# A change to a kernel

A Trainium2 kernel in raw Bass. Each change is traced through the code before it is run; then its result is given, and at the end why.

## The inputs

From the reference program:

~~~python
D_MODEL = 1024
BATCH = 1
SEQ = 512
DEPTH = 2
N_EVEN = (DEPTH + 1) // 2
N_ODD = DEPTH // 2
ALPHA = (2 * DEPTH) ** 0.25
BETA = (8 * DEPTH) ** -0.25
LN_EPS = 1e-5
SC_WIDTH = D_MODEL
SC_KERNEL = 3
SSM_INNER = D_MODEL
SSM_HEADDIM = 64
SSM_HEADS = SSM_INNER // SSM_HEADDIM
SSM_GROUPS = 2
SSM_STATE = 128
SSM_CONV = 4
SSM_CHUNK = 128
SSM_XBC = SSM_INNER + 2 * SSM_GROUPS * SSM_STATE
MIX0_IN = 3 * SC_WIDTH + SSM_INNER + SSM_XBC + SSM_HEADS
MIX0_OUT = SC_WIDTH + SSM_INNER
FOX_HEADS = 16
FOX_HEADDIM = D_MODEL // FOX_HEADS
FOX_WIDTH = FOX_HEADS * FOX_HEADDIM
FOX_IN = 3 * FOX_WIDTH + FOX_HEADS
FOX_BLOCK = 128
D_FF = 2816
FFN_KERNEL = 3
N_MIXERS = 2
N_ATTN_LAYERS = (DEPTH + N_MIXERS - 1) // N_MIXERS
N_GMLP_LAYERS = DEPTH // N_MIXERS
HEAD_DIM = 64
N_HEADS = D_MODEL // HEAD_DIM
N_KV_HEADS = N_HEADS // 4
KV_GROUP = N_HEADS // N_KV_HEADS
Q_WIDTH = N_HEADS * HEAD_DIM
KV_WIDTH = N_KV_HEADS * HEAD_DIM
QKV_WIDTH = Q_WIDTH + 2 * KV_WIDTH
GRID_W = 64
def setup_inputs(seed=0):
    out = dict(first_inputs(seed))
    for name, value in second_inputs(seed + 1).items():
        if name != "x":
            out[name + "_2"] = value
    return out
def setup_inputs(seed=0):
    import zlib
    import numpy as np
    out = dict(_drawn_inputs(seed))
    spreads = {}
    factors = {'ssm_conv_b': 8.0,
     'ssm_d': 3.624,
     'ssm_norm_g': 8.0,
     'ffn_conv_b': 8.0,
     'norm1_g_2': 3.237,
     'attn_q_norm_g_2': 8.0,
     'attn_k_norm_g_2': 8.0,
     'gmlp_b_in_2': 8.0,
     'gmlp_ln_g_2': 5.559,
     'gmlp_ln_b_2': 44.852,
     'gmlp_b_s_2': 5.918}
    for name, (base, spread) in spreads.items():
        noise = np.random.default_rng([zlib.crc32(name.encode()), seed]).standard_normal(out[name].shape)
        drawn = base * np.exp(spread * noise) if base else spread * noise
        out[name] = __import__('jax').numpy.asarray(drawn.astype(out[name].dtype))
    for name, factor in factors.items():
        out[name] = (out[name] * factor).astype(out[name].dtype)
    return out
~~~

## The kernel

This version passes the check below. Parts that the changes do not touch are left out, as marked.

~~~python
from contextlib import ExitStack
import numpy as np
import concourse.bass as bass
from concourse import mybir
F32 = mybir.dt.float32
F32R = mybir.dt.float32r
ALU = mybir.AluOpType
ACT = mybir.ActivationFunctionType
AX = mybir.AxisListType
P = 128
T = 512
NT = T // P
D = 1024
KD = D // P
# ... lines 15 to 20 left out
HD = 64
# ... lines 22 to 44 left out
U0 = {}
_n = 0
for _name, _k in UNITS:
    U0[_name] = _n
    _n += _k
TOTAL_UNITS = _n
NUNITS = dict(UNITS)
END = {k: U0[k] + NUNITS[k] for k in U0}
# ... lines 53 to 59 left out
K_BUILDS, Q_FIRST, Q1_STEPS = 4, 2, 20
EARLY = 2
# ... lines 62 to 100 left out
def build(nc, a, out):
    with ExitStack() as ctx:
        build_in(ctx, nc, a, out)
def build_in(ctx, nc, a, out):
# ... lines 105 to 122 left out
    xhi = take("xhi", [P, KD, T], F32R)
    xlo = take("xlo", [P, KD, T], F32R)
# ... lines 125 to 159 left out
    eps_ln = take("eps_ln", [P, 2])
    warm = take("warm", [P, 8])
    rowst = take("rowst", [P, 3, 64])
    ps = ctx.enter_context(nc.psum_tensor("ps", [P, 8, 512], F32))
# ... lines 164 to 208 left out
    kT = arena("kT", [P, 4, T], 16)
    oT2 = arena("oT2", [P, KD, T], 24)
    qr = arena("qr", [P, NT, 16, HD], 40)
    kr = arena("kr", [P, NT, 4, 2, HD], 56)
    q1raw = arena("q1raw", [P, NT, T], 64)
# ... lines 214 to 216 left out
    gcs = arena("gcs", [P, 2, NT, 2, HD], 80)
    sqb = actmem("sqb", [P, NT, T], 0)
    qn = actmem("qn", [P, T], 8)
    ra = actmem("ra", [P, T], 10)
    rb = actmem("rb", [P, T], 12)
    hsum = actmem("hsum", [P, 3, NT, 8], 14)
# ... lines 223 to 240 left out
    unit_done = sem("unit_done")
# ... lines 242 to 271 left out
    at_s, at_max, at_exp, at_rinv, at_tp, at_pt_a, at_pt_d, at_pv, at_r, at_o = (
# ... lines 273 to 275 left out
    q_sq, q_sum, q_std, q_step, v_ev, q1_copied, q1_sq, q1_step, bd_tp, bd_ev_a, bd_ev_d, qkg_in, q_tab = (
        sem(n) for n in ("q_sq", "q_sum", "q_std", "q_step", "v_ev", "q1_copied", "q1_sq", "q1_step", "build_tp",
                         "build_ev_act", "build_ev_dve", "qkg_in", "q_tab"))
# ... lines 279 to 289 left out
    blocks = [[("scw", a["sc_conv_w"][0].rearrange("k (c p) -> (k c) p", p=P), 24),
# ... lines 291 to 370 left out
    def sp_params(sp):
# ... lines 372 to 374 left out
        for i, name in enumerate(("ssm_dt_bias", "ssm_a_log", "ssm_d", "fox_b_f")):
            sp.dma_start(small[:, i], a[name].to_broadcast([P, 16])).then_inc(small_in, 16)
# ... lines 377 to 454 left out
    def _(pool):
# ... lines 456 to 458 left out
        def rope_q1():
            n = 0
            def step(ins):
                nonlocal n
                ins.then_inc(q1_step, 1)
                n += 1
            heads8 = lambda x: x.rearrange("p (h d) -> p h d", d=HD)
            pair = lambda x: x.rearrange("p (h d e) -> p h d e", d=HD // 2, e=2)
            for t in range(NT):
                pool.wait_ge(q1_copied, t + 1)
                pool.tensor_tensor(sqb[:, t], q1raw[:, t], q1raw[:, t], ALU.mult).then_inc(q1_sq, 1)
            pool.wait_ge(q_sum, 15)
            for t in range(NT):
                tabs = gcs[:, 0, t, 1].rearrange("p (d e) -> p d e", e=2)
# ... lines 473 to 498 left out
    def act_whi(act, start, e, j):
# ... lines 500 to 503 left out
        if not isinstance(u, int):
            act.wait_ge(unit_done, e + (start - RING + 1))
        elif u >= RING:
            act.wait_ge(unit_done, u - RING + 1)
        act.activation(whi[:, s], raw[:, s], ACT.Copy).then_inc(w_hi, 1)
# ... lines 509 to 516 left out
    def act_table(act):
        act.wait_ge(consts_in, 32)
        act.wait_ge(tab_tp, 1)
        act.activation(tab[:, 0:4 * P], ps[:, 0, :], ACT.Copy).then_inc(tab_ready, 1)
        act.wait_ge(tab_tp, 2)
        act.activation(tab[:, 4 * P:6 * P], ps[:, 1, 0:2 * P], ACT.Copy).then_inc(tab_ready, 1)
        act.wait_ge(small_in, 16 * 5)
        act.activation(wf_hi_t[:], wf_raw[:], ACT.Copy).then_inc(wf_hi, 1)
# ... lines 525 to 531 left out
    def act_xbc(act):
        S = U0["xbc"]
        def tap(e, j):
            if not isinstance(e, int) or e:
                act_whi(act, S + AHEAD, e, j)
            act.wait_ge(unit_done, e + (S + 1))
# ... lines 538 to 554 left out
    def act_narrow(act, q):
        act.wait_ge(narrow_mm, q + 1)
        act.activation(narrow[0:16], ps[0:16, 1], ACT.Copy).then_inc(narrow_ev, 1)
    def act_soft_exp(act, s_dve, s_act):
        act.wait_ge(s_dve, 3)
        act.activation(sm[:, 3], sm[:, 2], ACT.Exp, scale=-1.0).then_inc(s_act, 1)
# ... lines 561 to 563 left out
    def act_fv(act):
        S = U0["fv"]
        for e in range(8):
            act_whi(act, S + AHEAD, e, e % RING)
            if e == 6:
                act.activation(ident_r[:], ident, ACT.Copy).then_inc(mask_ready, 1)
                act.activation(cmask_r[:], cmask, ACT.Copy).then_inc(mask_ready, 1)
    def act_z(act):
        S = U0["z"]
        def silu(h):
            act.wait_ge(unit_done, S + 4 * h + 4)
            for t in range(NT):
                act.activation(zs[:, t, h * HALF:(h + 1) * HALF], ps[:, 4 * (1 - h) + t], ACT.Silu).then_inc(z_done, 1)
        for e in range(8):
# ... lines 578 to 582 left out
            if e == 3:
                act_soft_log(act, dts, dta)
                act.wait_ge(small_in, 16 * 5)
                act.activation(sm[:, 8, 0], small[:, 1], ACT.Exp).then_inc(dta, 1)
# ... lines 587 to 589 left out
    def act_mix(act):
        S = U0["scp"]
        for v in range(MIX):
            act_whi(act, S + AHEAD, v, v % 4)
            if v < 16 and v % 2:
                i, b = v // 4, v % 4 // 2
                act.wait_ge(unit_done, S + v + 1)
                if i:
                    act.wait_ge(sc_step, 8 * i + 4 * b - 6)
                act.activation(hb[:, b], ps[:, bank_f(v)], ACT.Copy).then_inc(sc_h, 1)
# ... lines 600 to 603 left out
    def act_ssd_at(act, v):
        if v in TOK_AT:
            for g in range(4 * v, 4 * v + 4, 2):
                t, r = divmod(g, 3)
                act.wait_ge(tok_tp, g + 1)
                if r < 2:
                    act.activation(xs_tok[:, t, r * HALF:(r + 1) * HALF], ps[:, g % 4], ACT.Copy).then_inc(tok_ev_a, 1)
                else:
                    act.activation(b_tok[:, t], ps[:, g % 4, 0:256], ACT.Copy).then_inc(tok_ev_a, 1)
        if v == CUMS_AT:
            act.wait_ge(dts, 15)
            act.activation(sm[:, 12], sm[:, 15], ACT.Exp).then_inc(dta, 1)
            act.activation(sm[:, 13], sm[:, 11], ACT.Exp).then_inc(dta, 1)
            act.activation(sm[:, 14], ps[:, 0, 64:128].rearrange("p (c h) -> p c h", c=NT), ACT.Exp).then_inc(dta, 1)
        if v in R_AT:
# ... lines 619 to 627 left out
            for g in range(2):
                m = mbuf[:, 8 * g:8 * g + 8]
                act.wait_ge(ssd_d, 16 * c + 8 * g + 8)
                act.activation(m, m, ACT.Exp, scale=-1.0).then_inc(ssd_e, 1)
# ... lines 632 to 637 left out
    def act_out0_head(act, split, step):
        act.wait_ge(scb_done, 8)
        act.wait_ge(gt_sq, 8)
        act.activation(mv[:], sumsq[:], ACT.Sqrt, scale=1.0 / HALF, bias=eps_ln[:, 0:1]).then_inc(gt_std, 1)
        step(2, 2, 0, 0)
        step(3, 3, 0, 0)
        for k in range(KD):
            act.wait_ge(gt_tp, k + 1)
            act.activation(ya_yb[:, 8 + k], ps[:, 4 + k % 4], ACT.Copy, scale=col("normg", k)).then_inc(gt_ev, 1)
        act.wait_ge(gt_ev, 8)
    def act_first_splits(act, src):
        for m in range(2):
            act.activation(ahi[:, m], src[:, 2 * m:2 * m + 2], ACT.Copy).then_inc(a_hi, 1)
    def act_jit(act, name, src, after_h0=None, last=False, head=None):
        H, S, A = PAIRS[name], U0[name], A0[name]
        def split(m0, e, j, k0):
            k = k0 + e
            x = src[:, 2 * k:2 * k + 2] if isinstance(k, int) else src[:, bass.ds(e * 2 + 2 * k0, 2)]
            act.activation(ahi[:, (m0 + j) % 2], x, ACT.Copy).then_inc(a_hi, 1)
        def step(m0, k0, e, j, whi_too=True):
            if whi_too:
                act_whi(act, S + m0 + 1, e, j)
            act.wait_ge(unit_done, e + (S + m0 - 1))
            split(m0, e, j, k0)
        first = 2
        if head:
            head(act, split, step)
            first = 4
# ... lines 666 to 682 left out
    def load_gb(act, dst, g_ap, b_ap):
        act.dma_start(dst[:, 0], g_ap.to_broadcast([P, D])).then_inc(gb_in, 16)
        act.dma_start(dst[:, 1], b_ap.to_broadcast([P, D])).then_inc(gb_in, 16)
    def act_ln_std(act, r, t):
        act.wait_ge(aggr_done, NT * r + t + 1)
        act.activation(std[:, t:t + 1], mv[:, t, 1:2], ACT.Sqrt, bias=eps_ln[:, 0:1]).then_inc(std_done, 1)
# ... lines 689 to 696 left out
    def act_ffn(act, L):
        S, FA, FD = U0[f"up{L}"], 66 * L, 110 * L
        for lo, hi, ada in FFN_PARTS:
            if lo == 10:
                act_first_splits(act, hid_ff)
            with act.Fori(lo, hi) as i:
                for b in range(2):
                    pr = i * 2 + b
                    act_whi(act, S + AHEAD, i * RING + 2 * b, 2 * b)
                    act.wait_ge(unit_done, i * RING + (S + 2 * b + 1))
# ... lines 707 to 716 left out
                    act.wait_ge(unit_done, i * RING + (S + 2 * b + 2))
# ... lines 718 to 723 left out
    def act_fox_qk(act):
        S = U0["fqk"]
        for e in range(16):
            dst, scale = (qhi, HD ** -0.5) if e < 8 else (khi, 1.0)
            act_whi(act, S + AHEAD, e, e % RING)
            act.wait_ge(unit_done, S + e + 1)
            act.activation(dst[:, e % 8], ps[:, bank_f(e)], ACT.Copy, scale=scale).then_inc(fqk_hi, 1)
# ... lines 731 to 736 left out
    def act_attn(act, A, ptb, causal, hook=None, build=None):
        B, G = 64 * A, 32 * A
        def p_out(w):
# ... lines 740 to 746 left out
            act.activation(ptb[:, z, 0:N], ps[:, TBANK, 0:N], ACT.Copy).then_inc(at_pt_a, 1)
# ... lines 748 to 770 left out
    def act_rms_tail(act, s, r, name, early):
# ... lines 772 to 774 left out
        for t in range(NT):
            if t == 2 and early:
# ... lines 777 to 782 left out
    def act_double_tail(act, r, name):
        def square(t):
# ... lines 785 to 789 left out
            act_rms_std(act, 0, t, 1.0 / D, eps_ln[:, 1:2])
        def norm(t, h):
            c = slice(h * HALF, (h + 1) * HALF)
            act.wait_ge(rms_rstd, t + 1)
            act.activation(nrm[:, t, c], xres[:, t, c], ACT.Copy, scale=rstd2[:, t:t + 1]).then_inc(nrm_done, 1)
# ... lines 795 to 810 left out
    def act_qkv(act):
        S = U0["qkv"]
        act.dma_start(cs[:], a["cs"].rearrange("(t p) a d -> p t a d", p=P)).then_inc(qkg_in, 16)
        act.dma_start(qkg[:, 0], a["attn_q_norm_g_2"].to_broadcast([P, HD])).then_inc(qkg_in, 16)
        act.dma_start(qkg[:, 1], a["attn_k_norm_g_2"].to_broadcast([P, HD])).then_inc(qkg_in, 16)
        for e in range(13):
            if e < 12:
                act_whi(act, S + AHEAD, e, e % 4)
            if e in (4, 8):
                hh = e // 4 - 1
                b0, nh = (4, 4) if hh == 0 else (0, 8)
                act.wait_ge(unit_done, S + e)
                if hh:
                    act.wait_ge(q_sum, 5)
                for t in range(NT):
                    act.activation(sqb[:, t, 0:nh * HD], ps[:, b0 + t, 0:nh * HD], ACT.Square).then_inc(q_sq, 1)
                if hh == 0:
                    for t in range(NT):
                        act.activation(v2[:, t], ps[:, b0 + t, 256:512], ACT.Copy).then_inc(v_ev, 1)
# ... lines 830 to 841 stand in the diff
    def act_build_at(act, g):
        p = g // 4 + 1
        if g % 4 == 0 and Q_FIRST <= p < 8:
            act.wait_ge(bd_tp, K_BUILDS + p + 1)
            act.activation(qT[:, p], ps[:, RBANK], ACT.Copy, scale=HD ** -0.5).then_inc(bd_ev_a, 1)
    def act_gate(act, s):
        act.wait_ge(gate_out, 64)
        act.dma_start(gate[:], gate_rows[s:s + 1].to_broadcast([P, D])).then_inc(gate_in, 16)
    def act_mlp(act, L):
        S = U0[f"mu{L}"]
        def unit(e, j):
            act_whi(act, S + AHEAD, e, j)
            act.wait_ge(unit_done, e + (S + 1))
# ... lines 855 to 866 left out
    def act_gv(act):
        S = U0["gv"]
        def load_bias(hh):
            if hh >= 2:
                act.wait_ge(gv_add, 4 * (hh - 1))
            c0 = GM_HALF + hh * HALF
            act.dma_start(bb[:, hh % 2], a["gmlp_b_in_2"][:, c0:c0 + HALF].to_broadcast([P, HALF])
                          ).then_inc(bb_in[hh % 2], 16)
        load_bias(0)
        load_bias(1)
        act.dma_start(bs_b[:], a["gmlp_b_s_2"][0].rearrange("g p -> (g p)").unsqueeze(0).to_broadcast([P, GM_GROUPS * P])
                      .rearrange("q (g p) -> q g p", g=GM_GROUPS)).then_inc(bs_in, 16)
        for e in range(25):
            if e < 24:
                act_whi(act, S + AHEAD, e, e % 4)
            if e == 2:
                for b in range(4):
                    act.wait_ge(ws_tp, b + 1)
                    act.activation(wsT[:, 4 * b:4 * b + 4], ps[:, b], ACT.Copy).then_inc(ws_ev, 1)
            if e == 3:
                for b in range(4):
                    act.wait_ge(rs_mm, b + 1)
                    act.activation(rs_b[:, 4 * b:4 * b + 4], ps[:, b], ACT.Copy).then_inc(rs_ev, 1)
            if e and e % 4 == 0:
                hh = e // 4 - 1
                for t in range(NT):
                    act.wait_ge(gv_add, 4 * hh + t + 1)
                    v = vg_part(t, 4 * hh, 4 * hh + 4)
                    act.activation(v, v, ACT.Gelu).then_inc(gv_gelu, 1)
                if hh + 2 < 6:
                    load_bias(hh + 2)
        act.wait_ge(gv_aggr, 4)
        act.activation(std[:], mv[:, :, 1], ACT.Sqrt, bias=eps_ln[:, 1:2]).then_inc(gv_std, 1)
    def act_gu(act):
        S = U0["gu"]
        for e in range(NGM):
            act_whi(act, S + AHEAD, e, e % 4)
            act.wait_ge(unit_done, S + e + 1)
# ... lines 905 to 918 left out
    def gate_head(s):
        def head(act, split, step):
# ... lines 921 to 930 left out
            act.wait_ge(unit_done, U0[("o", "md0", "go", "md1")[s]])
# ... lines 932 to 934 left out
    def _(act):
# ... lines 936 to 952 left out
        act.activation(wf_hi_t[:], wf_raw[:], ACT.Copy).then_inc(wf_hi, 1)
        act_fox_qk(act)
        act_fv(act)
        def beside_fox(g):
            if g == EARLY:
                act.wait_ge(unit_done, END["fv"])
                for t in range(2):
                    act.activation(vtok[:, t, HALF:], ps[:, 4 + t], ACT.Copy).then_inc(fv_ev_a, 1)
# ... lines 961 to 969 left out
        act_jit(act, "fo", oT1, head=fo_head)
        act_ln_tail(act, 2, "fo", a["ln_mix_g"][1:2], a["ln_mix_b"][1:2])
        act_xt(act, 3, lambda k: col("lnm1g", k), lambda k: col("lnm1b", k))
        act_ffn(act, 1)
        act_jit(act, "dn1", hid_ff, head=ffn_head(1))
        act_double_tail(act, 3, "dn1")
        norm_scale = lambda s: (lambda k: nscale[:, s, k:k + 1])
        norm_shift = lambda s: (lambda k: modc[:, s // 2, 24 * (s % 2) + k:24 * (s % 2) + k + 1])
        act_xt(act, 4, norm_scale(0), norm_shift(0))
# ... lines 979 to 984 stand in the diff
                act.wait_ge(at_o, 12)
                act_first_splits(act, oT2)
        act_attn(act, 1, ptb2, False, hook=beside, build=lambda g: act_build_at(act, g))
        for s, (name, src) in enumerate((("o", oT2), ("md0", hid_mlp), ("go", vg), ("md1", hid_mlp))):
            if name == "md0":
                act_mlp(act, 0)
            if name == "go":
                act_gv(act)
                act_gu(act)
# ... lines 994 to 998 left out
            if name == "md1":
                act_jit(act, name, src, last=True, head=gate_head(s))
            else:
                act_jit(act, name, src, after_h0=lambda: squares(0), head=gate_head(s))
                act_rms_tail(act, s + 1, r, name, early=name != "md0")
# ... lines 1004 to 1008 left out
    def dve_x_first(dve):
        for k in range(KD):
            dve.wait_ge(xt_tp, k + 1)
            dve.tensor_copy(xhi[:, k], ps[:, k % 4]).then_inc(xt_hi, 1)
            dve.wait_ge(xt_hi, k + 1)
            dve.tensor_tensor(xlo[:, k], ps[:, k % 4], xhi[:, k].bitcast(F32), ALU.subtract).then_inc(xt_lo, 1)
    def dve_xt(dve, q, resid=None):
        for k in range(KD):
            dve.wait_ge(xt_ev, KD * (q - 1) + k + 1)
            dve.tensor_copy(xhi[:, k], xf[:, k % 2]).then_inc(xt_hi, 1)
            dve.wait_ge(xt_hi, KD * q + k + 1)
            dve.tensor_tensor(xlo[:, k], xf[:, k % 2], xhi[:, k].bitcast(F32), ALU.subtract).then_inc(xt_lo, 1)
            if resid is not None:
                dve_resid(dve, resid, k)
    def dve_xbc(dve):
        with dve.Fori(0, 3) as i:
            for j in range(4):
                c, src = cv0[:, j % 2], ps[:, bank_f(j)]
                dve.wait_ge(xbc_aff, i * 4 + (j + 1))
                for k in range(3):
# ... lines 1029 to 1031 left out
                    dve.scalar_tensor_tensor(c[:, d:], src[:, :T - d], col("ssmw", i * 4 + (12 * (2 - k) + j)), c[:, d:],
                                             ALU.mult, ALU.add).then_inc(xbc_conv, 1)
    def dve_soft(dve, s_dve, s_act, base_mm, bias, positive, dst, beside=None):
        n = [0]
        def step(ins):
            ins.then_inc(s_dve, 1)
            n[0] += 1
            dve.wait_ge(s_dve, n[0])
        dve.wait_ge(f_mm, base_mm)
        step(dve.tensor_tensor(sm[:, 0], ps[:, 0, 0:64].rearrange("p (c h) -> p c h", c=NT),
                               bias.unsqueeze(1).to_broadcast([P, NT, 16]), ALU.add))
# ... lines 1043 to 1076 left out
    def dve_mix(dve):
        S = U0["scp"]
        for v in range(MIX):
# ... lines 1080 to 1085 left out
            if v >= 16:
# ... lines 1087 to 1089 left out
                dve.wait_ge(unit_done, S + v + 1)
# ... lines 1091 to 1095 left out
    def dve_ssd_at(dve, v):
# ... lines 1097 to 1124 left out
        if v in CB_AT:
            c = CB_AT.index(v)
            dve.wait_ge(ssd_cb, c + 1)
            dve.tensor_tensor(cbm[:], ps[:, 0, 0:256].rearrange("p (g t) -> p g t", g=2),
                              tri.unsqueeze(1).to_broadcast([P, 2, P]), ALU.mult).then_inc(ssd_cbm, 1)
# ... lines 1130 to 1134 left out
            for g in range(2):
                m = mbuf[:, 8 * g:8 * g + 8]
                dve.wait_ge(ssd_e, 2 * c + g + 1)
                dve.tensor_tensor(m, m, cbm[:, g].unsqueeze(1).to_broadcast([P, 8, P]), ALU.mult).then_inc(ssd_m, 1)
        if v in OFF_IN_AT[1:]:
            c = OFF_IN_AT.index(v)
            dve.wait_ge(ssd_y, 4 * c)
            dve.tensor_tensor(xs_tok[:, c], xs_tok[:, c], y_off[:], ALU.add).then_inc(ssd_y, 1)
# ... lines 1143 to 1145 left out
        if v in Y_AT:
# ... lines 1147 to 1149 left out
            if c < NT - 1:
# ... lines 1151 to 1153 left out
                else:
                    dve.wait_ge(ssd_prev, 2 * c)
                    dve.tensor_tensor(prev[:], st, prev[:], ALU.add).then_inc(ssd_prev, 1)
            dve.wait_ge(ssd_y, 4 * c + 1)
            dve.tensor_tensor(y, ps[:, 0:2].rearrange("p b n -> p (b n)"), y, ALU.add).then_inc(ssd_y, 1)
# ... lines 1159 to 1170 left out
    def dve_first_splits(dve, name, src):
        for m in range(2):
            dve.wait_ge(a_hi, A0[name] + m + 1)
            dve.tensor_tensor(alo[:, m], src[:, 2 * m:2 * m + 2], ahi[:, m].bitcast(F32), ALU.subtract).then_inc(a_lo, 1)
    def dve_jit(dve, name, src, after_h0, head=None, head_at=2, done=0):
        H, A = PAIRS[name], A0[name]
        def step(m0, k0, e, j):
            dve.wait_ge(a_hi, e + (A + m0 + 1))
            x = src[:, 2 * (k0 + e):2 * (k0 + e) + 2] if isinstance(e, int) else src[:, bass.ds(e * 2 + 2 * k0, 2)]
            s = (m0 + j) % 2
            dve.tensor_tensor(alo[:, s], x, ahi[:, s].bitcast(F32), ALU.subtract).then_inc(a_lo, 1)
        first = done
        if head:
# ... lines 1184 to 1186 left out
            first = head_at
# ... lines 1188 to 1192 left out
    def wait_tile(eng, r, name, t):
        if t < NT - 1:
            eng.wait_ge(tile_done, 3 * r + t + 1)
        else:
            eng.wait_ge(unit_done, END[name])
    def dve_ln_tile(dve, r, h, t):
        x = xres[:, t, h * HALF:(h + 1) * HALF]
        n = 8 * r + 4 * h + t + 1
        dve.scalar_tensor_tensor(x, x, ALPHA, ps[:, 4 * h + t], ALU.mult, ALU.add).then_inc(res_add, 1)
        dve.wait_ge(res_add, n)
        dve.bn_stats(stats[:, t, h], x).then_inc(stat_done, 1)
    def dve_ln_half0(dve, r, name):
        dve.wait_ge(unit_done, U0[name] + PAIRS[name])
# ... lines 1206 to 1255 left out
    def dve_resid(dve, r, k):
        def scale(t):
            dve.tensor_tensor(xres[:, t], nrm[:, t], gb[:, 0], ALU.mult).then_inc(res_mul, 1)
        def shift(t):
            dve.wait_ge(res_mul, 4 * r + t + 1)
            dve.tensor_tensor(xres[:, t], xres[:, t], gb[:, 1], ALU.add).then_inc(res_done, 1)
# ... lines 1262 to 1276 left out
    def dve_ffn(dve, L):
        FA, FD = 66 * L, 110 * L
        accf = acc[:].rearrange("p m n -> p (m n)")
        for lo, hi, ada in FFN_PARTS:
            if lo == 10:
                dve_first_splits(dve, f"dn{L}", hid_ff)
            with dve.Fori(lo, hi) as i:
                for b in range(2):
                    pr = i * 2 + b
                    for z, (x, half, w) in enumerate(((gt, 2 * b, "g"), (ut, 2 * b + 1, "u"))):
                        dve.wait_ge(ff_act, i * 6 + (FA + 3 * b + 1 + z))
                        for k in range(2):
# ... lines 1289 to 1291 left out
                            dve.scalar_tensor_tensor(x[:, b, d:], ps[:, bank_f(half), :T - d], col(f"cw{L}_{1 - k}{w}", pr),
                                                     x[:, b, d:], ALU.mult, ALU.add).then_inc(ff_dve, 1)
# ... lines 1294 to 1308 left out
    def dve_mod(dve, L):
        for b in range(12):
            dve.wait_ge(mod_tp, 12 * L + b + 1)
            dve.tensor_reduce(modc[:, L, 4 * b:4 * b + 4], ps[:, 4 + b % 4].rearrange("p (m n) -> p m n", n=P), AX.X,
                              ALU.add).then_inc(mod_sum, 1)
# ... lines 1314 to 1335 left out
    def dve_fv(dve, h, tiles):
        dve.wait_ge(unit_done, U0["fv"] + 4 * h + 4)
        for t in tiles:
            dve.tensor_copy(vtok[:, t, h * HALF:(h + 1) * HALF], ps[:, 4 * h + t]).then_inc(fv_ev, 1)
    def dve_attn(dve, A, oT, ptb, causal, hook=None):
# ... lines 1341 to 1347 left out
        for g in range(32 + LAG):
            if hook:
                hook(g)
            if g < 32:
                N = (QT[g % 4] + 1) * P if causal else T
                dve.wait_ge(at_s, G + g + 1)
# ... lines 1354 to 1363 left out
            if g % 4 == 1 and g > 4:
# ... lines 1365 to 1370 left out
                dve.tensor_copy(rdup[:].rearrange("p i (b d) -> p (i b) d", d=HD),
                                rowst[:, 2, 8 * pr:8 * pr + 8].unsqueeze(2).to_broadcast([P, 8, HD])).then_inc(at_rinv, 1)
# ... lines 1373 to 1375 left out
    def dve_gated_tile(dve, s, h, t):
# ... lines 1377 to 1379 left out
        dve.tensor_tensor(xres[:, t, c], part, xres[:, t, c], ALU.add).then_inc(res_add, 1)
    def dve_gated_half0(dve, s, name):
        dve.wait_ge(unit_done, U0[name] + PAIRS[name])
# ... lines 1383 to 1385 left out
    def dve_rms_tail(dve, s, name):
# ... lines 1387 to 1394 left out
        dve.tensor_scalar(mv[:, :, 1], sumsq[:, :, 0], 1.0 / D, EPS, ALU.mult, ALU.add).then_inc(half_sq, 1)
# ... lines 1396 to 1411 left out
    def dve_qkv(dve):
# ... lines 1413 to 1415 left out
        for z in range(2):
            g2 = qkg[:, z].rearrange("p (d e) -> p d e", e=2)
            dve.tensor_tensor(gcs[:, z, :, 0], cs[:, :, 0], qkg[:, z].unsqueeze(1).to_broadcast([P, NT, HD]), ALU.mult
                              ).then_inc(q_tab, 1)
            for e in range(2):
                sin = lambda x: x.rearrange("p t (d e) -> p t d e", e=2)[:, :, :, e]
                dve.tensor_tensor(sin(gcs[:, z, :, 1]), sin(cs[:, :, 1]),
                                  g2[:, :, 1 - e].unsqueeze(1).to_broadcast([P, NT, HD // 2]), ALU.mult).then_inc(q_tab, 1)
        dve.wait_ge(q_tab, 6)
# ... lines 1425 to 1461 stand in the diff
            dve.tensor_scalar(qT[:, p], ps[:, 2 + p], HD ** -0.5, None, ALU.mult).then_inc(bd_ev_d, 1)
    def dve_q1_sums(dve):
        for t in range(NT):
            dve.wait_ge(q1_sq, t + 1)
            dve.tensor_reduce(hsum[:, 0, t], sqb[:, t].rearrange("p (h d) -> p h d", d=HD), AX.X, ALU.add
                              ).then_inc(q_sum, 1)
    def dve_q1_rstd(dve):
        dve.wait_ge(q_std, 3)
        dve.reciprocal(hsum[:, 2], hsum[:, 1]).then_inc(q_sum, 1)
# ... lines 1471 to 1479 left out
    def dve_gm(dve):
        S = U0["gv"]
        part = lambda x: x.rearrange("p (c n) -> p c n", n=P)
        for hh in range(6):
            dve.wait_ge(unit_done, S + 4 * hh + 4)
            dve.wait_ge(bb_in[hh % 2], 16 * (hh // 2 + 1))
            for t in range(NT):
                dve.tensor_tensor(vg_part(t, 4 * hh, 4 * hh + 4), part(ps[:, 4 * ((hh + 1) % 2) + t]), part(bb[:, hh % 2]),
                                  ALU.add).then_inc(gv_add, 1)
            for t in range(NT):
                dve.wait_ge(gv_gelu, 4 * hh + t + 1)
                dve.bn_stats(stats[:, t, hh], vg_part(t, 4 * hh, 4 * hh + 4)).then_inc(gv_stat, 1)
# ... lines 1492 to 1503 left out
        for cc in range(NGM):
            b = cc % 2
            for r0, r1, g in gm_pieces(cc):
                dve.scalar_tensor_tensor(gk[r0:r1, b], rs_b[r0:r1, g], col("glnb", cc)[r0:r1], bs_b[r0:r1, g],
                                         ALU.mult, ALU.add).then_inc(gm_k, 1)
# ... lines 1509 to 1511 left out
            dve.scalar_tensor_tensor(gz[:, b].rearrange("p (n q) -> p n q", q=P),
                                     ps[:, cc % 4].rearrange("p (n q) -> p n q", q=P), col("glng", cc),
                                     gk[:, b].unsqueeze(1).to_broadcast([P, NT, P]), ALU.mult, ALU.add).then_inc(gm_z, 1)
# ... lines 1515 to 1529 left out
    def _(dve):
        dve.memset(tabraw[:], 0.0).then_inc(tab_zero, 1)
        dve.memset(eps_ln[:, 0:1], LN_EPS).then_inc(prep, 1)
        dve.memset(eps_ln[:, 1:2], EPS).then_inc(prep, 1)
# ... lines 1534 to 1595 left out
        for s, (name, src) in enumerate((("o", oT2), ("md0", hid_mlp), ("go", vg), ("md1", hid_mlp))):
# ... lines 1597 to 1609 left out
        pe.matmul(out, lh, rh, start=start, stop=False)
        pe.matmul(out, lh, rl, start=False, stop=False)
        return pe.matmul(out, ll, rh, start=False, stop=stop)
# ... lines 1613 to 1653 left out
    def pe_f(pe, name, freed, q=None, first=(), after=None):
        S, n = U0[name], NUNITS[name]
# ... lines 1656 to 1658 left out
        def unit(e, j):
            pe.wait_ge(w_lo, e + (S + 1))
            wh, wl = parts(j)
            for k in range(KD):
                ins = mm3(pe, ps[:, bank_f(j)], wh[:, k], wl[:, k], xhi[:, k], xlo[:, k], k == 0, k == KD - 1)
            ins.then_inc(unit_done, 1)
        for s, v in first:
            pe.wait_ge(s, v)
        if q == 0:
            for h in range(2):
                for e in range(3):
# ... lines 1670 to 1674 left out
                    for k in range(4 * h, 4 * h + 4):
                        if e == 0:
                            pe.wait_ge(xt_lo, k + 1)
                        ins = mm3(pe, ps[:, bank_f(e)], wh[:, k], wl[:, k], xhi[:, k], xlo[:, k], k == 0, k == KD - 1)
                    if h:
                        ins.then_inc(unit_done, 1)
# ... lines 1681 to 1683 left out
        elif q is not None:
            for k in range(KD):
                pe.wait_ge(xt_lo, KD * q + k + 1)
                for e in range(3):
# ... lines 1688 to 1690 left out
                    ins = mm3(pe, ps[:, bank_f(e)], wh[:, k], wl[:, k], xhi[:, k], xlo[:, k], k == 0, k == KD - 1)
                    if k == KD - 1:
                        ins.then_inc(unit_done, 1)
# ... lines 1694 to 1704 left out
                after(e)
        elif n // RING == 2:
            for e in range(RING, n):
                s, v = freed(1, e % RING)
                pe.wait_ge(s, v)
                unit(e, e % RING)
        else:
            with pe.Fori(1, n // RING) as i:
                for j in range(RING):
# ... lines 1714 to 1725 stand in the diff
                out = ps[:, bank0 + t]
                st = first and k == 0
                c = slice(t * P, (t + 1) * P)
                pe.matmul(out, lh[:, k, c], wh[:, k], start=st, stop=False, skip_group_check=True)
                pe.matmul(out, lh[:, k, c], wl[:, k], start=False, stop=False, skip_group_check=True)
                ins = pe.matmul(out, ll[:, k, c], wh[:, k], start=False, stop=False, skip_group_check=True)
        ins.then_inc(unit_done, 1)
    def pe_fv(pe):
        S = U0["fv"]
        for h in range(2):
# ... lines 1736 to 1739 left out
            for j in range(4):
                if h and j == 3:
                    pe.wait_ge(fv_ev, 4)
                    pe.wait_ge(mask_ready, 2)
                    for g in range(EARLY):
                        scores_fox(pe, g).then_inc(at_s, 1)
                pe_t_unit(pe, S + 4 * h, j, j, 4 * h, xhi[:, 2 * j:2 * j + 2], xlo[:, 2 * j:2 * j + 2], j == 0)
    def pe_t_tail(pe, u0, a_pair, bank0, q):
        for t, i in ((0, 0), (1, 0), (0, 1), (1, 1), (2, 0), (2, 1), (3, 0), (3, 1)):
# ... lines 1749 to 1753 left out
            out, c = ps[:, bank0 + t], slice(t * P, (t + 1) * P)
# ... lines 1755 to 1758 left out
            if t == NT - 1:
                ins.then_inc(unit_done, 1)
# ... lines 1761 to 1770 left out
    def pe_t_jit(pe, name, free, mid=None, head=None, q=None):
        H, S, A = PAIRS[name], U0[name], A0[name]
        for h in range(2):
            for s, v in free(h):
                pe.wait_ge(s, v)
            def unit(m0, e, j, first):
                pe.wait_ge(a_lo, e + (A + m0 + 1))
                s = (m0 + j) % 2
                pe_t_unit(pe, S + m0, e, j, 4 * h, ahi[:, s], alo[:, s], first)
# ... lines 1780 to 1803 left out
        S = U0["z"]
# ... lines 1805 to 1813 left out
    def pe_mix(pe):
        S = U0["scp"]
        pe.wait_ge(z_done, 4)
        for v in range(MIX):
# ... lines 1818 to 1825 left out
            ins.then_inc(unit_done, 1)
# ... lines 1827 to 1911 left out
    def pe_attn(pe, A, ptb, causal, scores, v_of, build=None, begun=0):
# ... lines 1913 to 1927 left out
        def spread(pr):
            pe.wait_ge(at_rinv, 8 * A + pr + 1)
            if build:
                pe.wait_ge(bd_ev_a, K_BUILDS + min(pr + 1, 8 - Q_FIRST))
# ... lines 1932 to 1935 left out
        for g in range(32 + LAG + 1):
            if begun <= g < 32:
                if g >= 2:
                    pe.wait_ge(at_exp, B + 2 * g - 2)
                scores(pe, g).then_inc(at_s, 1)
# ... lines 1941 to 1957 left out
            if build:
                build(g)
    def scores_fox(pe, g):
# ... lines 1961 to 1966 left out
        for b, (r, bank) in enumerate(halves):
            pe.matmul(ps[:, bank, 0:N], hot[r, 2 * p + b:2 * p + b + 1].to_broadcast([64, P]), cumx[r, 0:N], start=False, stop=False)
        for r, bank in halves:
            ins = pe.matmul(ps[:, bank, i * P:N], ident_r[:], cmask_r[:], start=False, stop=True)
        return ins
    def scores_gqa(pe, g):
        p, i = divmod(g, 4)
        if g == 1:
            pe.wait_ge(bd_ev_d, Q_FIRST)
        if g == LAG:
            pe.wait_ge(q1_copied, 4)
        if i == 0:
            pe.wait_ge(bd_ev_d, min(p + 1, Q_FIRST))
            pe.wait_ge(bd_ev_a, max(K_BUILDS, K_BUILDS + p + 1 - Q_FIRST))
        for c in range(2):
            for b in range(2):
                r, n = slice(64 * b, 64 * b + 64), slice(256 * c, 256 * c + 256)
                ins = pe.matmul(ps[:, 2 * (g % 2) + b, n], qT[r, p, i * P:(i + 1) * P], kT[r, p // 2, n],
                                start=True, stop=True)
        return ins
    def pe_qkv(pe):
        S = U0["qkv"]
        def units(h, js):
            for j in js:
                pe_t_unit(pe, S + 4 * h, j, j, 4 * ((h + 1) % 2), xhi[:, 2 * j:2 * j + 2], xlo[:, 2 * j:2 * j + 2], j == 0,
                          blocks=None if h else 32 + 2 * j)
        pe.wait_ge(res_add, 32)
        for j in range(4):
            units(0, [j])
            if j == 0:
                for k in range(4, KD):
# ... lines 1998 to 2017 stand in the diff
        ins.then_inc(bd_tp, 1)
    def pe_build_at(pe, g):
        p = g // 4 + 1
        if g % 4 == 0 and Q_FIRST <= p < 8:
            if p > Q_FIRST:
                pe.wait_ge(at_rc, 8 + p - Q_FIRST)
            if p >= 4:
                pe.wait_ge(q1_step, Q1_STEPS)
            pe_build_q(pe, p, RBANK)
# ... lines 2027 to 2035 left out
    def pe_gm(pe):
        S, SU = U0["gv"], U0["gu"]
        def unit(e0, j, b, blocks=None):
            pe_t_unit(pe, S, e0 + j, j, 4 * b, xhi[:, 2 * j:2 * j + 2], xlo[:, 2 * j:2 * j + 2], j == 0, blocks=blocks)
# ... lines 2040 to 2050 left out
        for j in range(4):
            unit(0, j, 1, blocks=48 + 2 * j)
# ... lines 2053 to 2075 left out
        for e in range(NGM):
# ... lines 2077 to 2082 left out
            for k in range(KD):
                ins = mm3(pe, ps[:, bank_f(e)], wh[:, k], wl[:, k], xhi[:, k], xlo[:, k], k == 0, k == KD - 1)
            ins.then_inc(unit_done, 1)
# ... lines 2086 to 2088 left out
    def _(pe):
# ... lines 2090 to 2095 left out
        pe_t_jit(pe, "out0", q=1, free=lambda h: ((ssd_y, 14),) if h == 0 else ((gt_ev, 8),),
                 mid=lambda pe: pe_gate_tp(pe, 0), head=lambda pe: pe_gate_tp(pe, 4))
        pe_f(pe, "up0", lambda i, j: (ff_dve, i * 10 + (5 * (j // 2) - 10 + 2 + 2 * (j % 2))), q=1, first=((res_add, 8),))
        pe_t_jit(pe, "dn0", q=2, free=lambda h: ((xt_ev, 8),) if h == 0 else ((mod_done, 1),),
                 head=lambda pe: pe_mod(pe, 0))
        pe_f(pe, "fqk", lambda i, j: (fqk_lo, i * 4 + (j - 3)), q=2, first=((res_add, 16),),
             after=lambda e: pe_forget(pe, e))
        pe_fv(pe)
        pe_attn(pe, 0, ptb1, True, scores_fox, lambda h, c: vtok[:, c, h * HD:(h + 1) * HD], begun=EARLY)
        pe_t_jit(pe, "fo", q=3, free=lambda h: ((at_exp, 64),) if h == 0 else ((at_pt_a, 32), (at_pt_d, 32), (at_o, 8)))
        pe_f(pe, "up1", lambda i, j: (ff_dve, i * 10 + (110 + 5 * (j // 2) - 10 + 2 + 2 * (j % 2))), q=3,
             first=((res_add, 24),))
        pe_t_jit(pe, "dn1", q=4, free=lambda h: ((xt_ev, 24),) if h == 0 else ((mod_done, 2),),
# ... lines 2109 to 2115 stand in the diff
        pe_gm(pe)
        pe_t_jit(pe, "go", q=7, free=lambda h: ((gm_z, NGM),) if h == 0 else ((gu_ev, NGM),))
        pe_f(pe, "mu1", lambda i, j: (mlp_done, i * 4 + (j + 29)), q=7, first=((res_add, 56),))
        pe_t_jit(pe, "md1", free=lambda h: ((xt_ev, 56),) if h == 0 else ((mlp_done, 64),))
def kernel(**inputs):
    import concourse.bacc as bacc
    from concourse.bass_utils import run_bass_kernel_spmd
    nc = bacc.Bacc("TRN2", target_bir_lowering=False, num_devices=1)
    consts, cs, onehot = host_constants()
# ... lines 2125 to 2130 left out
    build(nc, aps, out)
    r = run_bass_kernel_spmd(nc, [arrays], core_ids=[0])
    return r.results[0]["out"]
~~~

## The check

Each version is built for the chip and then run in the instruction-level simulator with its race detector on. The run must end, and the outputs must be finite and agree with the reference within bounds. A version can fail by a data race, a semaphore race, a deadlock, NaN or inf, wrong values, a read of memory that it has not written, or a refusal by the build. The simulator fills memory that was never written with NaN and refuses most reads of bytes that still belong to an earlier tile.

## Change 1, to the kernel above

~~~diff
--- before.py
+++ after.py
@@ -830,12 +830,11 @@
                 act.wait_ge(q_sum, 5 * hh + 4)
                 act.activation(hsum[:, 1, :, 0:nh], hsum[:, 0, :, 0:nh], ACT.Sqrt, scale=1.0 / HD,
                                bias=eps_ln[:, 1:2]).then_inc(q_std, 1)
-        for j in range(K_BUILDS):
-            act.wait_ge(bd_tp, j + 1)
-            act.activation(kT[:, j], ps[:, j], ACT.Copy).then_inc(bd_ev_a, 1)
-        act.wait_ge(unit_done, END["qkv"])
-        for t in range(NT):
-            act.activation(q1raw[:, t], ps[:, 4 + t], ACT.Copy).then_inc(q1_copied, 1)
+            if e == 10:
+                for j in range(K_BUILDS):
+                    act.wait_ge(bd_tp, j + 1)
+                    act.activation(kT[:, j], ps[:, j], ACT.Copy).then_inc(bd_ev_a, 1)
+        act.activation(warm[:, 7:8], eps_ln[:, 0:1], ACT.Exp)
     def act_q1_std(act):
         act.wait_ge(q_sum, 14)
         act.activation(hsum[:, 1], hsum[:, 0], ACT.Sqrt, scale=1.0 / HD, bias=eps_ln[:, 1:2]).then_inc(q_std, 1)
@@ -979,6 +978,10 @@
         act_next_whi(act, "dn1", 2)
         act_qkv(act)
         def beside(g):
+            if g == 1:
+                act.wait_ge(unit_done, END["qkv"])
+                for t in range(NT):
+                    act.activation(q1raw[:, t], ps[:, 4 + t], ACT.Copy).then_inc(q1_copied, 1)
             if g == 4:
                 act_q1_std(act)
             if g == 28:
@@ -1425,37 +1428,39 @@
         for hh in range(2):
             b0, nh = (4, 4) if hh == 0 else (0, 8)
             w = nh * HD
+            z = 1 - hh
+            v3 = lambda x: x[:, 0:w].rearrange("p (h d) -> p h d", d=HD)
+            pair = lambda x: x[:, 0:w].rearrange("p (h d e) -> p h d e", d=HD // 2, e=2)
+            def step(ins):
+                nonlocal n
+                ins.then_inc(q_step, 1)
+                n += 1
+            dve.wait_ge(unit_done, U0["qkv"] + 4 * hh + 4)
             for t in range(NT):
+                src = ps[:, b0 + t]
+                tabs = gcs[:, z, t, 1].rearrange("p (d e) -> p d e", e=2)
+                if n:
+                    dve.wait_ge(q_step, n)
+                step(dve.tensor_tensor(v3(ra), v3(src), gcs[:, z, t, 0].unsqueeze(1).to_broadcast([P, nh, HD]), ALU.mult))
+                for e in range(2):
+                    step(dve.tensor_tensor(pair(rb)[:, :, :, e], pair(src)[:, :, :, 1 - e],
+                                           tabs[:, :, e].unsqueeze(1).to_broadcast([P, nh, HD // 2]), ALU.mult))
+                dve.wait_ge(q_step, n)
+                step(dve.tensor_tensor(qr[:, t, 0:8] if hh else qr[:, t, 8:12], v3(ra), v3(rb), ALU.add))
                 dve.wait_ge(q_sq, 4 * hh + t + 1)
                 dve.tensor_reduce(hsum[:, 0, t, 0:nh], sqb[:, t, 0:w].rearrange("p (h d) -> p h d", d=HD), AX.X, ALU.add
                                   ).then_inc(q_sum, 1)
             dve.wait_ge(q_std, hh + 1)
             dve.reciprocal(hsum[:, 2, :, 0:nh], hsum[:, 1, :, 0:nh]).then_inc(q_sum, 1)
             dve.wait_ge(q_sum, 5 * hh + 5)
-            z = 1 - hh
+            dve.wait_ge(q_step, n)
             for t in range(NT):
-                src = ps[:, b0 + t, 0:w].rearrange("p (h d) -> p h d", d=HD)
-                v3 = lambda x: x[:, 0:w].rearrange("p (h d) -> p h d", d=HD)
-                pair = lambda x: x[:, 0:w].rearrange("p (h d e) -> p h d e", d=HD // 2, e=2)
-                tabs = gcs[:, z, t, 1].rearrange("p (d e) -> p d e", e=2)
-                def step(ins):
-                    nonlocal n
-                    ins.then_inc(q_step, 1)
-                    n += 1
-                if n:
-                    dve.wait_ge(q_step, n)
-                step(dve.tensor_tensor(v3(qn), src, hsum[:, 2, t, 0:nh].unsqueeze(2).to_broadcast([P, nh, HD]), ALU.mult))
-                dve.wait_ge(q_step, n)
-                step(dve.tensor_tensor(v3(ra), v3(qn), gcs[:, z, t, 0].unsqueeze(1).to_broadcast([P, nh, HD]), ALU.mult))
-                for e in range(2):
-                    step(dve.tensor_tensor(pair(rb)[:, :, :, e], pair(qn)[:, :, :, 1 - e],
-                                           tabs[:, :, e].unsqueeze(1).to_broadcast([P, nh, HD // 2]), ALU.mult))
-                dve.wait_ge(q_step, n)
                 if hh:
-                    step(dve.tensor_tensor(qr[:, t, 0:8], v3(ra), v3(rb), ALU.add))
+                    step(dve.tensor_tensor(qr[:, t, 0:8], qr[:, t, 0:8],
+                                           hsum[:, 2, t, 0:8].unsqueeze(2).to_broadcast([P, 8, HD]), ALU.mult))
                 else:
-                    twice = lambda x: v3(x).unsqueeze(2).to_broadcast([P, 4, 2, HD])
-                    step(dve.tensor_tensor(kr[:, t], twice(ra), twice(rb), ALU.add))
+                    step(dve.tensor_tensor(kr[:, t], qr[:, t, 8:12].unsqueeze(2).to_broadcast([P, 4, 2, HD]),
+                                           hsum[:, 2, t, 0:4].unsqueeze(2).unsqueeze(3).to_broadcast([P, 4, 2, HD]), ALU.mult))
         assert n == 40
         for p in range(Q_FIRST):
             dve.wait_ge(bd_tp, K_BUILDS + p + 1)
@@ -1714,12 +1719,14 @@
                     s, v = freed(i, j)
                     pe.wait_ge(s, v)
                     unit(i * RING + j, j)
-    def pe_t_unit(pe, start, e, j, bank0, lh, ll, first, blocks=None):
+    def pe_t_unit(pe, start, e, j, bank0, lh, ll, first, blocks=None, mid=None):
         slot = (start + j) % RING
         pe.wait_ge(w_lo, e + (start + 1))
         wh = whi[:, slot].rearrange("p (k n) -> p k n", k=2)
         wl = wlo[:, slot].rearrange("p (k n) -> p k n", k=2)
         for k in range(2):
+            if mid and k:
+                mid()
             if blocks is not None:
                 pe.wait_ge(xt_lo, blocks + k + 1)
             for t in range(NT):
@@ -1998,20 +2005,26 @@
                     pe_xt_late(pe, 4, k)
         pe.wait_ge(xt_ev, 32)
         units(1, range(4))
-        pe.wait_ge(q_step, 5 * 3 + 1)
+        pe.wait_ge(q_step, 15)
+        pe.wait_ge(q_sq, 4)
         pe.wait_ge(v_ev, 4)
-        units(2, range(3))
-        pe.wait_ge(q_step, 20 + 5 * 3 + 1)
+        units(2, range(2))
+        pe.wait_ge(q_step, 35)
+        pe.wait_ge(q_sq, 8)
         for h in range(4):
             for t in range(NT):
                 ins = pe.transpose(ps[:, h, t * P:(t + 1) * P], kr[:, t, h].rearrange("p b d -> p (b d)"), ident)
             ins.then_inc(bd_tp, 1)
-        units(2, [3])
+        units(2, [2])
         pe.wait_ge(q_step, 40)
         for p in range(Q_FIRST):
             if p == 0:
                 pe.wait_ge(bd_ev_a, K_BUILDS)
             pe_build_q(pe, p, 2 + p)
+        def early(k=None):
+            for g in range(EARLY):
+                scores_gqa(pe, g).then_inc(at_s, 1)
+        pe_t_unit(pe, S + 8, 3, 3, 4, xhi[:, 6:8], xlo[:, 6:8], False, mid=early)
     def pe_build_q(pe, p, bank):
         for t in range(NT):
             ins = pe.transpose(ps[:, bank, t * P:(t + 1) * P], qr[:, t, 2 * p:2 * p + 2].rearrange("p b d -> p (b d)"), ident)
@@ -2109,7 +2122,7 @@
                  head=lambda pe: pe_mod(pe, 1))
         pe_qkv(pe)
         pe_attn(pe, 1, ptb2, False, scores_gqa, lambda h, c: v2[:, c, (h // 4) * HD:(h // 4 + 1) * HD],
-                build=lambda g: pe_build_at(pe, g))
+                build=lambda g: pe_build_at(pe, g), begun=EARLY)
         pe_t_jit(pe, "o", q=5, free=lambda h: ((at_exp, 128),) if h == 0 else ((at_o, 16), (at_pt_a, 64), (at_pt_d, 64)))
         pe_f(pe, "mu0", lambda i, j: (mlp_done, i * 4 + (j - 3)), q=5, first=((res_add, 40),))
         pe_t_jit(pe, "md0", q=6, free=lambda h: ((xt_ev, 40),) if h == 0 else ((mlp_done, 32),))
~~~

### Trace

1. The hunks, in diff order.
 - `act_qkv`: the `kT` copies (banks 0-3, `bd_tp` to `bd_ev_a`) move into the loop at `e == 10`. The `q1raw` copies leave. One `Exp` into `warm[:, 7:8]` is added.
 - `beside`: at g == 1, ACT waits END["qkv"] and copies banks 4-7 to `q1raw`, incrementing `q1_copied`.
 - `dve_qkv`: rotation comes first, straight from `ps[:, b0 + t]` into `ra`, `rb` and `qr`. The scale by `hsum[:, 2]` comes last, and `qr[:, t, 8:12]` is scratch for K.
 - `pe_t_unit`: gains `mid`.
 - `pe_qkv`: the `q_step` waits become 15 and 35, with `q_sq` waits of 4 and 8. Units are split 2+1+1, and two early score groups sit inside the last unit.
 - `pe_attn(1)`: `begun=EARLY`.

2. DVE counts. A tile gives one `ra` step, two `rb` steps and one add, so four tiles give 16. The scale loop gives 4, total 20 per half, and `assert n == 40` holds. In half 0, tile 3 takes `q_step` 13, 14, 15, then the add is 16. All DVE reads of banks 4-7 are therefore done at 15. In half 1, tile 3's `rb` steps end at 20+12+3 = 35. Both new PE constants match the last PSUM read.

3. Is each same-engine RAW on DVE guarded? `dve.wait_ge(q_step, n)` stands before each add, before each tile's `ra` write, and before the scale loop. `hsum[:, 2]` is read after `q_sum` 5*hh+5. The half-1 reduce overwrites `hsum[:, 0]` after DVE has waited `q_std` 1, so ACT's Sqrt has read it. Closed.

4. Values and shapes. The rotation is linear and rstd is one value per head and token, so rotating before scaling gives the same product. `hsum[:, 2, t, 0:4]` with two unsqueezes is [P,4,1,1], broadcast to [P,4,2,HD]. `qr[:, t, 8:12].unsqueeze(2)` is [P,4,1,HD]. Output `kr[:, t]` is [P,4,2,HD]. In the rotation only one tensor input is in PSUM, which VectorE allows.

5. Can `qr[:, t, 8:12]` clash with the second Q half? The K scratch is read by steps 17-20. `rope_q1` starts after `q1_copied`, which follows END["qkv"], and PE reached that only after `q_step` 40. Closed. The in-place multiply on `qr[:, t, 0:8]` reads and writes the same elements, and PE transposes them only after `q_step` 40.

6. PE bank reuse. `units(2, range(2))` writes banks 4-7 after `q_step` 15, `q_sq` 4 and `v_ev` 4, which cover both DVE and ACT readers. K transposes write banks 0-3 after `q_step` 35 and `q_sq` 8, again both readers. `kr` was complete at step 20. Q builds use banks 2 and 3 after `bd_ev_a` 4.

7. Does ACT block at `e == 10`? It needs `bd_tp` 4. PE needs units 8 and 9, `q_step` 35 and `q_sq` 8. ACT gave `q_sq` 8 at e == 8. DVE reaches 35 after `q_std` 1, and later gets `q_std` 2 from the same e == 8 block. Unit 10 follows the transposes and needs nothing from the `kT` copies. No cycle is found here.

8. Early scores. g = 0 writes banks 0 and 1 and waits `bd_ev_d` 1 and `bd_ev_a` max(4, 3) = 4. g = 1 writes banks 2 and 3 and waits `bd_ev_d` 2, after DVE read both Q builds. `mid()` runs between k = 0 and k = 1 of the last unit, which accumulates in banks 4-7. The scores' `start=True` clears only banks 0-3, because the Trainium skill's PSUM page limits the cleared zero region to the written bank and quadrants. The replaced unit call has start S+8, j = 3, bank 4 and `xhi[:, 6:8]`, the same as `units(2, [3])`. `begun=EARLY` skips g = 0 and 1, so `at_s` is incremented once per group.

9. Moved `q1raw` copy. Could PE overwrite banks 4-7 first? `scores_gqa` at g == LAG waits `q1_copied` 4. ACT at g = 1 needs group 0, whose scores are already issued, and END["qkv"], whose unit waits for no exponential. The value of LAG and the DVE hook that calls `dve_q1_sums` are left out. A cycle would need that call at or before DVE's group 0, and nothing printed shows it.

10. The added `Exp` reads `eps_ln[:, 0:1]`, which DVE memset at the start. It writes one warm column that no printed line reads.

11. Two engines on one bank. ACT at e == 4 does `act.wait_ge(unit_done, S + e)`, that is S+4, then Square on `ps[:, 4 + t, 0:256]`, then Copy of `ps[:, 4 + t, 256:512]`. The new DVE code does `dve.wait_ge(unit_done, U0["qkv"] + 4 * hh + 4)`, also S+4, then three reads of `ps[:, 4 + t]`. Does anything order them? DVE's `dve.wait_ge(q_sq, 4 * hh + t + 1)` stands after that tile's add, so it covers the reduce only. ACT waits for no `q_step`. On tile 0 nothing orders ACT's Square of bank 4 against DVE's `ra` and `rb` reads of bank 4.

12. How did the old order close this? DVE read PSUM only after `q_std` hh+1. ACT issued that after its squares and, in half 0, after the V copies too. The diff removes that order. For tile 1 DVE waits `q_sq` 1 only, so ACT's second Square on bank 5 is unordered as well. The V copies of banks 4-7 are unordered with DVE's reads of the later tiles. In half 1, ACT waits S+8 and `q_sum` 5, and DVE waits S+8, so bank 0 repeats the case.

13. Are two reads harmless? The PSUM page of the Trainium skill says ScalarE and VectorE on one bank and quadrant at once raise `PSUM_COLLISION`. Read with read is included, disjoint columns too, and colliding readers mostly get wrong data. Three DVE reads of bank 4 start on the same count that ACT's Square waits for, so overlap is possible. The bytes are not changed by either side, so a detector that looks only for a writer would stay silent.

14. Weighing. Counts, PE waits, scratch reuse and the early scores close. The remaining fault is the unordered ACT and DVE pair on banks 4-7, met first at qkv unit 4, then on banks 0-3. It stands on every schedule, because no wait separates the pair. The forecast is a PSUM bank conflict, held with moderate confidence because both accesses are reads. A hang through the unprinted DVE hook is only possible.

Verdict before the run: it fails with a data race (chance of passing: 45 in 100).

### Result

The version failed with a data race.

~~~text
PsumBankConflict: PSUM bank conflict (core 0): Activation READ(ps) and the earlier DVE READ(ps) both use PSUM bank 4, partitions 0-31, and nothing orders them: the earlier instruction is DVE instruction #918 and engine Activation is only synchronized with DVE instructions through #909.
Prior Instruction I-7646 : DVE TensorTensor out=[dt.float32@rb_136_set+1:[[512, 128], [2, 128]]] in=[dt.float32@ps_set+2048:[[4096, 128], [2, 128]], dt.float32@gcs_132_set+577:[[1024, 128], [0, 4], [2, 32]]] op=AluOpType.mult  update:S[q_step]++1
Current Instruction I-3849 : ACT Activation wait:S[unit_done]>=228 out=[dt.float32@sqb_133_set:[[2048, 128], [1, 256]]] in=[dt.float32@ps_set+2048:[[4096, 128], [1, 256]], 0, 1, 0] func=ActivationFunctionType.Square  update:S[q_sq]++1
~~~

## Trying a fix

Steps 11 and 12 found this. The message shows DVE #918, a `rb` product reading bank 4, unordered with ACT's `Square` under `unit_done` 228. DVE must wait before its PSUM reads: `q_sq` 4*hh+t+1, and in half 0 also `v_ev` t+1, since ACT's V copy is its last read of that bank.

~~~diff
--- before.py
+++ after.py
@@ -1438,4 +1438,7 @@
             dve.wait_ge(unit_done, U0["qkv"] + 4 * hh + 4)
             for t in range(NT):
+                dve.wait_ge(q_sq, 4 * hh + t + 1)
+                if hh == 0:
+                    dve.wait_ge(v_ev, t + 1)
                 src = ps[:, b0 + t]
                 tabs = gcs[:, z, t, 1].rearrange("p (d e) -> p d e", e=2)
@@ -1448,5 +1451,4 @@
                 dve.wait_ge(q_step, n)
                 step(dve.tensor_tensor(qr[:, t, 0:8] if hh else qr[:, t, 8:12], v3(ra), v3(rb), ALU.add))
-                dve.wait_ge(q_sq, 4 * hh + t + 1)
                 dve.tensor_reduce(hsum[:, 0, t, 0:nh], sqb[:, t, 0:w].rearrange("p (h d) -> p h d", d=HD), AX.X, ALU.add
                                   ).then_inc(q_sum, 1)
~~~

Each bank passes from ACT to DVE: after `v_ev` t+1 in half 0 and `q_sq` 5+t in half 1 ACT reads it no more before PE rewrites it. ACT issues those squares and copies before it waits for this half's `q_sum`, so no cycle arises, and the `q_step` counts stay. The `sqb` reduce is still covered. What remains open is the early scores and the later `q1raw` copy against left-out hook lines, which the first fault may have hidden. Chance of passing: 77 in 100.

The patched version passed the check.

The run confirms that waits on `q_sq` and, in half 0, `v_ev` before DVE's PSUM reads remove the conflict in both halves; the patched version was not run on a chip. This cures the fault by real order. It gives up some overlap: all four Squares precede the V copies, so half 0's first rotation waits for all of them. The `unit_done` wait left before the loop is now redundant.

## Why change 1 failed

The rule that decides is the one of step 13, from the Trainium skill's PSUM page: two engines must not use one bank and quadrant at once, and a read against a read counts. A shared release by TensorE orders each reader after the matmul, but not the readers among themselves.

Before the change, DVE read PSUM behind `q_std` hh+1, which ACT issued after its Squares and, in half 0, its V copies. If the reads overlap, a chip is harmed too.

The trace in hindsight. The forecast was right. Step 11 decided it by setting ACT's `unit_done` S+4 beside DVE's equal count and noting that `q_sq` guarded only the reduce; step 12 named what had protected the reads. The doubt in step 13, that a detector might ignore two reads, is settled: the check reports them. Step 9 rested on left-out lines, LAG and the DVE hook; the patched version keeps the moved `q1raw` copy and the early scores and runs to the end. The repeat on banks 0-3 in half 1 is closed by the same `q_sq` wait.

To carry over. When a change lets VectorE read a PSUM bank directly instead of after ScalarE's result, check that waits, directly or through a chain, order the two engines' reads wherever they share that bank and a 32-partition quadrant. Two such reads released by the same TensorE count can still collide, even on disjoint columns. The rule covers writes as well, and any two of TensorE, ScalarE and VectorE.
